# MoE combine rewritten: weighted pair sum on TensorE through diagonal matrices, gating moved to VectorE, expert PSUM tiles merged into two-bank tensors

A Trainium2 kernel in raw Bass, reviewed for correctness before it was run.

## The reference

~~~python
import math
import jax, jax.numpy as jnp
from jax import lax
import numpy as np
D_MODEL = 1024
BATCH = 1
SEQ = 2048
DEPTH = 1
D_MIX = D_MODEL
DN_WIDTH = D_MIX // 2
DN_HEADS = 4
DN_HEAD_DIM = DN_WIDTH // DN_HEADS
DN_CONV = 4
DN_CHUNK = 64
CF_WIDTH = D_MIX - DN_WIDTH
CF_KERNEL = 31
IN_COLS = 4 * DN_WIDTH + 2 * DN_HEADS + 2 * CF_WIDTH
N_GROUPS = 8
EXPERTS_PER_GROUP = 8
N_EXPERTS = N_GROUPS * EXPERTS_PER_GROUP
TOP_K = 2
D_EXPERT = D_MODEL // 2
MOE_BLOCK = 128
EPS = 1e-6
N_MOD = 6
kernel_name = "hybrid_deltanet_conformer_hmoe_block"
F32 = jnp.float32
def rms_norm(x, w):
    xf = x.astype(F32)
    y = xf * lax.rsqrt(jnp.mean(xf * xf, axis=-1, keepdims=True) + EPS)
    return (y * w.astype(F32)).astype(x.dtype)
def layer_norm(x, w, b):
    xf = x.astype(F32)
    mu = jnp.mean(xf, axis=-1, keepdims=True)
    xc = xf - mu
    var = jnp.mean(xc * xc, axis=-1, keepdims=True)
    return (xc * lax.rsqrt(var + EPS) * w.astype(F32) + b.astype(F32)).astype(x.dtype)
def l2norm(x):
    return x * lax.rsqrt(jnp.sum(x * x, axis=-1, keepdims=True) + EPS)
def causal_depthwise_conv(x, w):
    K, C = w.shape
    return lax.conv_general_dilated(
        x, w[:, None, :].astype(x.dtype), window_strides=(1,), padding=[(K - 1, 0)],
        dimension_numbers=("NWC", "WIO", "NWC"), feature_group_count=C)
def gated_delta_rule(q, k, v, g, beta):
    B, S, H, dk = q.shape
    dv = v.shape[-1]
    C = DN_CHUNK
    N = S // C
    def chunks(t):
        t = jnp.moveaxis(t, 2, 1)
        return t.reshape((B, H, N, C) + t.shape[3:])
    q, k, v, g, beta = chunks(q), chunks(k), chunks(v), chunks(g), chunks(beta)
    q = q * (dk ** -0.5)
    g = jnp.cumsum(g, axis=-1)
    causal = jnp.tril(jnp.ones((C, C), dtype=bool))
    strict = jnp.tril(jnp.ones((C, C), dtype=bool), -1)
    decay = jnp.exp(jnp.where(causal, g[..., :, None] - g[..., None, :], -jnp.inf))
    k_beta = k * beta[..., None]
    a = jnp.where(strict, jnp.einsum("bhncd,bhnsd->bhncs", k_beta, k) * decay, 0.0)
    rhs = jnp.concatenate([v * beta[..., None], k_beta * jnp.exp(g)[..., None]], axis=-1)
    sol = lax.linalg.triangular_solve(a, rhs, left_side=True, lower=True, unit_diagonal=True)
    u, w = sol[..., :dv], sol[..., dv:]
    attn = jnp.einsum("bhncd,bhnsd->bhncs", q, k) * decay
    q_g = q * jnp.exp(g)[..., None]
    g_last = g[..., -1]
    k_dec = k * jnp.exp(g_last[..., None] - g)[..., None]
    def step(state, inp):
        u_c, w_c, attn_c, qg_c, kd_c, gl_c = inp
        v_new = u_c - jnp.einsum("bhcd,bhde->bhce", w_c, state)
        o = jnp.einsum("bhcd,bhde->bhce", qg_c, state) + jnp.einsum("bhcs,bhse->bhce", attn_c, v_new)
        state = state * jnp.exp(gl_c)[..., None, None] + jnp.einsum("bhcd,bhce->bhde", kd_c, v_new)
        return state, o
    xs = tuple(jnp.moveaxis(t, 2, 0) for t in (u, w, attn, q_g, k_dec, g_last))
    state0 = jnp.zeros((B, H, dk, dv), F32)
    _, o = lax.scan(step, state0, xs)
    o = jnp.moveaxis(o, 0, 2).reshape(B, H, S, dv)
    return jnp.moveaxis(o, 1, 2)
def hybrid_mixer(h, w_in, dn_conv_w, dn_a_log, dn_dt_bias, dn_norm_w,
                 cf_pw1_b, cf_dw_w, cf_dw_b, cf_ln_w, cf_ln_b, w_out):
    B, S, _ = h.shape
    proj = jnp.einsum("bsd,de->bse", h, w_in)
    qkv, z, b_logit, a_logit, cf_in = jnp.split(
        proj, [3 * DN_WIDTH, 4 * DN_WIDTH, 4 * DN_WIDTH + DN_HEADS, 4 * DN_WIDTH + 2 * DN_HEADS], axis=-1)
    qkv = jax.nn.silu(causal_depthwise_conv(qkv, dn_conv_w))
    q, k, v = jnp.split(qkv.astype(F32), 3, axis=-1)
    q = l2norm(q.reshape(B, S, DN_HEADS, DN_HEAD_DIM))
    k = l2norm(k.reshape(B, S, DN_HEADS, DN_HEAD_DIM))
    v = v.reshape(B, S, DN_HEADS, DN_HEAD_DIM)
    beta = jax.nn.sigmoid(b_logit.astype(F32))
    g = -jnp.exp(dn_a_log.astype(F32)) * jax.nn.softplus(a_logit.astype(F32) + dn_dt_bias.astype(F32))
    o = gated_delta_rule(q, k, v, g, beta)
    zg = jax.nn.silu(z.astype(F32).reshape(B, S, DN_HEADS, DN_HEAD_DIM))
    o = (rms_norm(o, dn_norm_w) * zg).reshape(B, S, DN_WIDTH).astype(h.dtype)
    cf = jax.nn.glu(cf_in + cf_pw1_b, axis=-1)
    cf = causal_depthwise_conv(cf, cf_dw_w) + cf_dw_b
    cf = jax.nn.silu(layer_norm(cf, cf_ln_w, cf_ln_b))
    mixed = jnp.concatenate([o, cf.astype(h.dtype)], axis=-1)
    return jnp.einsum("bsd,de->bse", mixed, w_out)
def hierarchical_moe(h, w_router_group, b_router_group, w_router_expert, b_router_expert,
                     w_gate, w_up, w_down):
    B, S, D = h.shape
    T = B * S
    xt = h.reshape(T, D)
    grp_prob = jax.nn.softmax(jnp.dot(xt, w_router_group).astype(F32) + b_router_group.astype(F32), axis=-1)
    grp_p, grp_idx = lax.top_k(grp_prob, 1)
    exp_logits = (jnp.dot(xt, w_router_expert).astype(F32) + b_router_expert.astype(F32))
    exp_logits = exp_logits.reshape(T, N_GROUPS, EXPERTS_PER_GROUP)
    sel = jnp.take_along_axis(exp_logits, grp_idx[:, :, None], axis=1)[:, 0]
    top_p, top_local = lax.top_k(jax.nn.softmax(sel, axis=-1), TOP_K)
    top_p = top_p / jnp.sum(top_p, axis=-1, keepdims=True)
    weights = grp_p * top_p
    expert_id = grp_idx * EXPERTS_PER_GROUP + top_local
    n_assign = T * TOP_K
    flat_e = expert_id.reshape(-1)
    flat_w = weights.reshape(-1)
    flat_tok = jnp.arange(n_assign, dtype=jnp.int32) // TOP_K
    order = jnp.argsort(flat_e)
    sorted_e = flat_e[order]
    counts = jnp.bincount(flat_e, length=N_EXPERTS)
    padded = (counts + MOE_BLOCK - 1) // MOE_BLOCK * MOE_BLOCK
    start = jnp.cumsum(counts) - counts
    pend = jnp.cumsum(padded)
    pstart = pend - padded
    dest = pstart[sorted_e] + jnp.arange(n_assign, dtype=jnp.int32) - start[sorted_e]
    n_blocks = -(-n_assign // MOE_BLOCK) + N_EXPERTS
    rows = n_blocks * MOE_BLOCK
    row_tok = jnp.zeros((rows,), jnp.int32).at[dest].set(flat_tok[order])
    row_w = jnp.zeros((rows,), F32).at[dest].set(flat_w[order])
    block_start = jnp.arange(n_blocks, dtype=jnp.int32) * MOE_BLOCK
    block_e = jnp.minimum(jnp.sum(pend[None, :] <= block_start[:, None], axis=1), N_EXPERTS - 1)
    def run_block(args):
        tok, e = args
        xb = xt[tok]
        hid = jax.nn.silu(jnp.dot(xb, w_gate[e])) * jnp.dot(xb, w_up[e])
        return jnp.dot(hid, w_down[e])
    y = lax.map(run_block, (row_tok.reshape(n_blocks, MOE_BLOCK), block_e))
    y = y.reshape(rows, D) * row_w[:, None].astype(y.dtype)
    out = jnp.zeros((T, D), y.dtype).at[row_tok].add(y)
    return out.reshape(B, S, D)
def setup_inputs(seed: int = 0) -> dict:
    key = jax.random.key(seed)
    ks = jax.random.split(key, 32)
    L, D = DEPTH, D_MODEL
    nrm = lambda k, shape, s: jax.random.normal(k, shape, F32) * s
    gain = lambda k, shape: 1.0 + 0.02 * jax.random.normal(k, shape, F32)
    dt = jnp.exp(jax.random.uniform(ks[7], (L, DN_HEADS), F32) * (math.log(0.1) - math.log(1e-3)) + math.log(1e-3))
    return {
        "x": nrm(ks[0], (BATCH, SEQ, D), 1.0),
        "c": nrm(ks[1], (BATCH, D), 1.0),
        "w_ada": nrm(ks[2], (L, D, N_MOD * D), 0.5 * D ** -0.5),
        "b_ada": nrm(ks[3], (L, N_MOD * D), 0.02),
        "norm_pre_mix": gain(ks[4], (L, D)),
        "norm_post_mix": gain(ks[5], (L, D)),
        "w_in": nrm(ks[6], (L, D, IN_COLS), D ** -0.5),
        "dn_conv_w": nrm(ks[8], (L, DN_CONV, 3 * DN_WIDTH), DN_CONV ** -0.5),
        "dn_a_log": jnp.log(jax.random.uniform(ks[9], (L, DN_HEADS), F32, 1.0, 16.0)),
        "dn_dt_bias": dt + jnp.log(-jnp.expm1(-dt)),
        "dn_norm_w": gain(ks[10], (L, DN_HEAD_DIM)),
        "cf_pw1_b": nrm(ks[11], (L, 2 * CF_WIDTH), 0.02),
        "cf_dw_w": nrm(ks[12], (L, CF_KERNEL, CF_WIDTH), CF_KERNEL ** -0.5),
        "cf_dw_b": nrm(ks[13], (L, CF_WIDTH), 0.02),
        "cf_ln_w": gain(ks[14], (L, CF_WIDTH)),
        "cf_ln_b": nrm(ks[15], (L, CF_WIDTH), 0.02),
        "w_out": nrm(ks[16], (L, D_MIX, D), D_MIX ** -0.5),
        "norm_pre_ffn": gain(ks[17], (L, D)),
        "norm_post_ffn": gain(ks[18], (L, D)),
        "w_router_group": nrm(ks[19], (L, D, N_GROUPS), D ** -0.5),
        "b_router_group": nrm(ks[20], (L, N_GROUPS), 0.01),
        "w_router_expert": nrm(ks[21], (L, D, N_EXPERTS), D ** -0.5),
        "b_router_expert": nrm(ks[22], (L, N_EXPERTS), 0.01),
        "w_gate": nrm(ks[23], (L, N_EXPERTS, D, D_EXPERT), D ** -0.5),
        "w_up": nrm(ks[24], (L, N_EXPERTS, D, D_EXPERT), D ** -0.5),
        "w_down": nrm(ks[25], (L, N_EXPERTS, D_EXPERT, D), D_EXPERT ** -0.5),
    }
def reference(x, c, w_ada, b_ada, norm_pre_mix, norm_post_mix, w_in, dn_conv_w, dn_a_log, dn_dt_bias,
              dn_norm_w, cf_pw1_b, cf_dw_w, cf_dw_b, cf_ln_w, cf_ln_b, w_out, norm_pre_ffn, norm_post_ffn,
              w_router_group, b_router_group, w_router_expert, b_router_expert, w_gate, w_up, w_down):
    c_act = jax.nn.silu(c)
    for l in range(DEPTH):
        mod = jnp.einsum("bd,de->be", c_act, w_ada[l]) + b_ada[l]
        shift1, scale1, gate1, shift2, scale2, gate2 = jnp.split(mod[:, None, :], N_MOD, axis=-1)
        h = rms_norm(x, norm_pre_mix[l]) * (1.0 + scale1) + shift1
        h = hybrid_mixer(h, w_in[l], dn_conv_w[l], dn_a_log[l], dn_dt_bias[l], dn_norm_w[l],
                         cf_pw1_b[l], cf_dw_w[l], cf_dw_b[l], cf_ln_w[l], cf_ln_b[l], w_out[l])
        x = x + gate1 * rms_norm(h, norm_post_mix[l])
        h = rms_norm(x, norm_pre_ffn[l]) * (1.0 + scale2) + shift2
        h = hierarchical_moe(h, w_router_group[l], b_router_group[l], w_router_expert[l], b_router_expert[l],
                             w_gate[l], w_up[l], w_down[l])
        x = x + gate2 * rms_norm(h, norm_post_ffn[l])
    return x
_drawn_inputs = setup_inputs
def setup_inputs(seed=0):
    import zlib
    import numpy as np
    out = dict(_drawn_inputs(seed))
    spreads = {}
    factors = {'cf_ln_b': 2.693, 'norm_post_ffn': 8.0, 'b_router_expert': 2.887}
    for name, (base, spread) in spreads.items():
        noise = np.random.default_rng([zlib.crc32(name.encode()), seed]).standard_normal(out[name].shape)
        drawn = base * np.exp(spread * noise) if base else spread * noise
        out[name] = __import__('jax').numpy.asarray(drawn.astype(out[name].dtype))
    for name, factor in factors.items():
        out[name] = (out[name] * factor).astype(out[name].dtype)
    return out
~~~

## The kernel before

This version passed the check below.

Parts that the change does not touch are left out, as marked.

~~~python
from contextlib import ExitStack
import numpy as np
import concourse.bass as bass
from concourse import mybir
from concourse.alu_op_type import AluOpType as ALU
P = 128
SEQ, D = 2048, 1024
NCH = SEQ // P
KD = D // P
HEADS, HD = 4, 128
DNW = HEADS * HD
CFW = D - DNW
CFG = CFW // P
DNT, CFT = 4, 31
QKVG = 3 * DNW // P
ZH = (DNW + 2 * HEADS) // 2
COL_Z, COL_BA, COL_CFA, COL_CFB = 3 * DNW, 4 * DNW, 4 * DNW + 2 * HEADS, 4 * DNW + 2 * HEADS + CFW
IN_COLS = COL_CFB + CFW
LEVELS = 7
NG, EPG = 8, 8
NE = NG * EPG
NR = NG + NE
DE = 512
KE = DE // P
EPS = 1e-6
ROOT_D = float(D) ** 0.5
HB = P // 2
PAIRS = NE // 2
GROUPS, EACH = 11, 4
FULL = 9
LONG, SHORT = 2 * GROUPS, EACH * GROUPS
POS = LONG + SHORT
SHORTS = [j for j in range(SHORT) if j < EACH * FULL or j % EACH != EACH - 1]
QB = P // 4
STEPS = 2 * SEQ // HB + GROUPS + len(SHORTS) - GROUPS
I_START = POS
I_SHORT = I_START + LONG + 1
I_STEP = I_SHORT + SHORT
I_COLS = I_STEP + STEPS + 1
INV = LEVELS - 2
ADA = 6 * D // 512
ADA_FIRST = 4
PT = 32
RANK_BITS, STEP_BITS, WIDTH_BITS = 11, 7, 2
AT_STEP, AT_WIDTH, AT_ROW = 1 << RANK_BITS, 1 << (RANK_BITS + STEP_BITS), 1 << (RANK_BITS + STEP_BITS + WIDTH_BITS)
FREE_ROW = 1 << 14
SCRATCH = "Internal"
F32, BF16, I32, U32 = mybir.dt.float32, mybir.dt.bfloat16, mybir.dt.int32, mybir.dt.uint32
ACT = mybir.ActivationFunctionType
AXX = mybir.AxisListType.X
CH_C, CH_NPRE, CH_NFFN = 0, KD, 2 * KD
CH_DNW = 3 * KD
CH_CFB = CH_DNW + QKVG * DNT
CH_CFW = CH_CFB + 2 * CFG
CH_DWB = CH_CFW + CFG * CFT
CH_LNW, CH_LNB = CH_DWB + CFG, CH_DWB + 2 * CFG
CH_COLS = CH_DWB + 3 * CFG
C_ID, C_UI, C_US, C_LS, C_ONE, C_LV = 0, 1, 2, 3, 4, 5
C_MATS = 5 + LEVELS
R_ADA, R_NPM, R_NPF = 0, 6 * D, 7 * D
R_DNN = 8 * D
R_ALOG, R_DT, R_RB = R_DNN + HD, R_DNN + HD + HEADS, R_DNN + HD + 2 * HEADS
R_COLS = R_RB + NR
BK = P // 2
BLOCKS = [(h, half) for h in range(HEADS) for half in range(2)]
SWAPPED = {1: (), 2: (2, 3), 3: (1, 3), 4: (2, 3), 5: (1, 3), 6: ()}
# ... lines 67 to 77 left out
def in_turns(src, dst):
    way = lambda b: (side_at(src, *b), side_at(dst, *b))
    rank = {b: sum(way(o) == way(b) for o in BLOCKS[:n]) for n, b in enumerate(BLOCKS)}
    return sorted(BLOCKS, key=lambda b: (rank[b], way(b)[0] ^ way(b)[1], way(b)[0]))
def over_cols(ap, n):
    return ap.unsqueeze(2).to_broadcast([ap.shape[0], ap.shape[1], n])
def over_heads(ap, n):
    return ap.unsqueeze(1).to_broadcast([ap.shape[0], n, ap.shape[1]])
def build_mixer(nc, t, dram):
    sems = []
    with ExitStack() as own:
        def sb(name, shape, dt=F32):
            return own.enter_context(nc.sbuf_tensor(name, shape, dt))
        def sem(name):
            sems.append(nc.alloc_semaphore(name))
# ... lines 93 to 110 left out
        KD_, KX = sb("K_diag", [P, HEADS, BK]), sb("K_cross", [P, HEADS, BK])
        AT = [sb("A_level0", [P, HEADS, BK]), sb("A_level1", [P, HEADS, BK])]
        Q, NT = sb("Q", [P, HEADS, BK]), sb("NT", [P, 2, 4 * BK])
        M, S = sb("M", [P, HEADS, P]), sb("S", [P, HEADS, P])
# ... lines 115 to 141 left out
        def ps(name, shape):
            return own.enter_context(nc.psum_tensor(name, shape, F32))
# ... lines 144 to 203 left out
        WIN_PARTS = ((COL_CFA, COL_CFA + CFW), (COL_CFB, COL_CFB + CFW), (0, DNW), (DNW, 2 * DNW),
                     (2 * DNW, 3 * DNW), (COL_Z, COL_BA + 2 * HEADS))
        def chunk(ap, i):
            return ap[bass.ds(i, 1)].rearrange("o p d -> (o p) d")
        ITEMS = ((COL_CFA, 1, cfa_ps, v_evac, 0), (COL_CFB, 0, cfb_ps, z_evac, 0),
# ... lines 209 to 213 left out
        def _(sp):
# ... lines 215 to 240 left out
            for n, (first, last) in enumerate(WIN_PARTS):
# ... lines 242 to 244 left out
                if n == 5:
                    sp.wait_ge(ada_ps, 4)
                sp.dma_start(t.win[:, :, first:last], dram["w_in"][:, :, first:last]).then_inc(win_in[n], 16)
            for n in range(ADA_FIRST, ADA):
                load_ada(n)
# ... lines 250 to 266 left out
        def _(pe):
# ... lines 268 to 296 left out
            def front_transposes(j):
# ... lines 298 to 302 left out
                mm.then_inc(xnT_ps, 1)
            def project(j, first, last):
                for g in range(first, last):
                    col, bank, written, reader, same = ITEMS[g // 4]
# ... lines 307 to 453 left out
            def head_transposes(i):
# ... lines 455 to 457 left out
                mm.then_inc(oT_ps, 1)
            def project_out(i, first, last):
                if first:
                    pe.wait_ge(cf_ready, i + 1)
                    pe.wait_ge(h2T_ready, i)
                else:
                    pe.wait_ge(oT_ready, i + 1)
                if isinstance(i, int) and i == 0:
                    pe.wait_ge(wout_in[1 if first else 0], 16)
                    pe.wait_ge(sum_read, ADA)
                for half in range(2):
                    for k in range(first, last):
                        mm = pe.matmul(wide[:, half * 512:(half + 1) * 512], mixT[:, k, :],
                                       t.wout[:, k, half * 512:(half + 1) * 512], start=(k == HEADS), stop=(k == HEADS - 1))
                if not first:
                    mm.then_inc(mix_ps, 1)
            def router_transposes(i):
                pe.wait_ge(h2n_ready, i + 1)
                hv = h2n[:].rearrange("p (q k) -> p k q", k=KD)
                for k in range(KD):
                    mm = pe.transpose(wideT[:, k, :], hv[:, k, :], ident)
                mm.then_inc(h2T_ps, 1)
            def router(i, lns):
# ... lines 481 to 545 left out
            pe.wait_ge(adab_in, 48)
            pe.matmul(ada_sum[:, 0:2 * KD], barow, ident[0:2 * KD, 0:2 * KD], start=True, stop=True).then_inc(adab_ps, 1)
            ada(0)
            front_transposes(0)
# ... lines 550 to 576 left out
        def _(act):
            def front_ss(j):
                act.wait_ge(x_loaded, 16 * (j + 1))
                act.wait_ge(x_rstd, j)
                act.activation(junk[:], xin[:], ACT.Square, accum_out=ss0).then_inc(x_ss, 1)
            def front_hT(j, first=0, last=KD):
                act.wait_ge(xnT_ps, j + 1)
                act.wait_ge(z_ps, j)
                for k in range(first, last):
                    ins = act.activation(hT[:, k, :], pj[1 - k // 4][:, k % 4, :], ACT.Identity, bias=t.B1[:, k:k + 1],
                                         scale=t.A1[:, k:k + 1])
                if last == KD:
                    ins.then_inc(hT_ready, 1)
            def front_glu_a(j):
                act.wait_ge(cfa_ps, j + 1)
                act.wait_ge(halo_cf, j + 1)
                for g in range(CFG):
                    ins = act.activation(cfpre[:, g, CFT - 1:], pj[1][:, g, :], ACT.Identity, bias=t.halfb[:, g:g + 1], scale=0.5)
                ins.then_inc(cfa_evac, 1)
            def front_glu_b(j):
                act.wait_ge(cfb_ps, j + 1)
                act.wait_ge(glu_done, j)
                for g in range(CFG):
                    ins = act.activation(glut[:, g, :], pj[0][:, g, :], ACT.Tanh,
                                         bias=t.halfb[:, CFG + g:CFG + g + 1], scale=0.5)
                ins.then_inc(cfb_evac, 1)
            def front_qkv(j, n, written, evac):
# ... lines 604 to 608 left out
            def front_z(j):
# ... lines 610 to 612 left out
                znf = zn[:].rearrange("p h c -> p (h c)")
                act.activation(znf[:, 0:ZH], pjf[0][:, 0:ZH], ACT.Silu)
                act.activation(znf[:, ZH:DNW], pjf[1][:, 0:DNW - ZH], ACT.Silu)
                act.copy(bar, pjf[1][:, DNW - ZH:ZH]).then_inc(z_evac, 1)
            def front_gates(j):
# ... lines 618 to 631 left out
            def qkv(i):
                act.wait_ge(dn_tap, 12 * (i + 1))
                act.wait_ge(oS_ps, i)
                act.activation(qkvT[:], cv[:], ACT.Silu).then_inc(qkv_act, 1)
                act.wait_ge(qkv_act, i + 1)
                act.activation(sq[:], qkvT[:, 0:HEADS, :], ACT.Square).then_inc(qk_sq, 1)
            def key_squares(i):
                act.wait_ge(kr_ps, i + 1)
# ... lines 640 to 643 left out
                for h in range(HEADS):
                    ins = act.activation(tmp[:, h, :], krow[:, h, :], ACT.Square, accum_out=ssk[:, h:h + 1])
                ins.then_inc(ssk_ready, 1)
            def ln_square(i):
                act.wait_ge(xc_ready, i + 1)
                act.wait_ge(ssq_ps, i + 1)
                act.activation(lnsq, xc[:], ACT.Square).then_inc(xc_sq, 1)
            def ln_act(i):
                act.wait_ge(cfn_ready, i + 1)
                act.wait_ge(lg_ps, i)
                for g in range(CFG):
                    ins = act.activation(mixT[:, HEADS + g, :], xc[:, g, :], ACT.Silu,
                                         bias=t.chp[:, CH_LNB + g:CH_LNB + g + 1],
                                         scale=t.chp[:, CH_LNW + g:CH_LNW + g + 1])
                ins.then_inc(cf_ready, 1)
            def first_evac(i):
# ... lines 660 to 680 left out
            def last_p_evac(i):
                act.wait_ge(p6_ps, i + 1)
                act.wait_ge(n6_ps, i)
                act.activation(P6[rows(1), :, :], b5[rows(1), 0:2, :].rearrange("p a (b c) -> p (a b) c", b=2),
                               ACT.Copy, scale=-1.0).then_inc(p6_ready, 1)
            def last_n_evac(i):
                act.wait_ge(n6_ps, i + 1)
# ... lines 688 to 694 left out
            def mix_squares(i):
                act.wait_ge(mix_ps, i + 1)
                act.activation(junk[:], wide[:], ACT.Square, accum_out=ss1).then_inc(mix_ss, 1)
            def x1_squares(i):
                act.wait_ge(x1_ready, i + 1)
                act.activation(junk[:], x1[:], ACT.Square, accum_out=ss2).then_inc(x1_ss, 1)
            def h2(i):
                act.wait_ge(h2T_ps, i + 1)
                for k in range(KD):
                    ins = act.activation(mixT[:, k, :], wideT[:, k, :], ACT.Identity, bias=t.B2[:, k:k + 1],
                                         scale=t.A2[:, k:k + 1])
                ins.then_inc(h2T_ready, 1)
            def ada_evac(n):
# ... lines 708 to 771 left out
            act.wait_ge(params_in, 32)
            act.activation(cact[:], t.chp[:, CH_C:CH_C + KD], ACT.Silu).then_inc(c_silu, 1)
            front_ss(0)
            ada_evac(0)
# ... lines 776 to 811 left out
        def _(pool):
# ... lines 813 to 878 left out
            def ln_rstd(i):
# ... lines 880 to 882 left out
                pool.wait_ge(lnr_ps, i)
                pool.tensor_tensor(lnd, ident, lnr[:].to_broadcast([P, P]), ALU.mult).then_inc(lnd_ready, 1)
            def state(i):
                pool.wait_ge(kS_ps, i + 1)
# ... lines 887 to 944 left out
        def _(dve):
# ... lines 946 to 956 left out
            def front_glu(j):
# ... lines 958 to 961 left out
                dve.scalar_tensor_tensor(new, glut[:], 1.0, new, ALU.add, ALU.mult).then_inc(glu_done, 1)
            def cf_rounds(j, first, last):
                for r in range(first, last):
                    if r == 0:
                        dve.wait_ge(glu_done, j + 1)
# ... lines 967 to 1072 left out
            def output(i):
# ... lines 1074 to 1083 left out
                dve.tensor_reduce(oss, o2[:], AXX, ALU.add).then_inc(o_ss, 1)
            def gate(i):
                dve.wait_ge(o_rs, i + 1)
                dve.tensor_tensor(o1[:], o1[:], over_cols(orr, P), ALU.mult).then_inc(o_scaled, 1)
# ... lines 1088 to 1102 left out
            def logits(i):
                dve.wait_ge(lg_ps, i + 1)
                dve.wait_ge(lg_out, 16 * i)
                dve.tensor_tensor(lgs[:], m_lg, t.rbias[:], ALU.add).then_inc(lg_ready, 1)
            o2_ready, o_scaled, scale_biased = sem("o2_ready"), sem("o_scaled"), sem("scale_biased")
            def ada_read(n):
                dve.wait_ge(sum_ps, n + 1)
# ... lines 1110 to 1136 left out
            def turn(i, before, front, ahead):
# ... lines 1138 to 1179 left out
                if front:
                    dn_conv(j, 2, v_evac)
                gate(i)
                if front:
                    front_ba(j)
# ... lines 1185 to 1187 left out
            LATE, FIRST_LATE = 27, 20
            dve.memset(bias, 0.0).then_inc(bias_cleared, 1)
            dve.wait_ge(params_in, 32)
            dve.tensor_reduce(selc[:], ident[:, 0:P:PT], AXX, ALU.add).then_inc(selc_set, 1)
            for l in range(INV + 1):
                dve.tensor_copy(t.cst[rows(1), C_LV + l, 0:BK], t.cst[rows(1), C_LV + l, BK:P])
# ... lines 1194 to 1239 left out
MATS = ("w_gate", "w_up", "w_down")
# ... lines 1241 to 1253 left out
def build_routing(nc, r, t, dram):
    with ExitStack() as own:
        def sb(name, shape, dt=F32):
            return own.enter_context(nc.sbuf_tensor(name, shape, dt))
        def sem(name):
            return t.ctx.enter_context(nc.semaphore(name))
# ... lines 1260 to 1282 left out
        rk = own.enter_context(nc.psum_tensor("rank_ps", [P, NCH * NE], F32))
        ip = own.enter_context(nc.psum_tensor("info_ps", [P, 512], F32))
        cb = own.enter_context(nc.psum_tensor("count_ps", [P, 512], F32))
        tb = own.enter_context(nc.psum_tensor("table_ps", [P, 512], F32))
        cn, ccol, nr, basr = cb[:, 0:NE], cb[0:NE, NE:NE + 1], cb[:, 2 * NE:2 * NE + POS], cb[:, 4 * NE:5 * NE]
        loaded, step, shifted, gexp, need_e2, e2, m_ready, rank_ps, perm_ready, order_ps, diag_ready, base_ps = map(
            sem, ("route_in", "route_step", "group_shifted", "group_exp", "gap_ready", "gap_exp", "choices_ready",
                  "rank_ps", "perm_ready", "order_ps", "diag_ready", "base_ps"))
        where_ready, row_made, step_made, table_ps = map(sem, ("where_ready", "row_made", "step_made", "table_ps"))
        info_ready, ready = sem("info_ready"), sem("route_ready")
        begun_ready, short_ps = sem("begun_ready"), sem("short_ps")
        block = own.enter_context(nc.Block())
        @block.sync
        def _(sp):
# ... lines 1297 to 1312 left out
        def _(pool):
# ... lines 1314 to 1322 left out
            pool.indirect_dma_start(out=r.xg[:], out_offset=None, in_=dram["h2"],
                                    in_offset=bass.IndirectOffsetOnAxis(ap=r.gcol[:], axis=0),
                                    bounds_check=SEQ - 1, oob_is_err=False).then_inc(r.x_in, 16)
            pool.wait_ge(r.x_in, 16)
# ... lines 1327 to 1358 left out
        def _(dve):
# ... lines 1360 to 1400 left out
            G = lg[:, :, 0:NG]
            E = lg[:, :, NG:NR].rearrange("p t (g e) -> p t g e", g=NG)
# ... lines 1403 to 1488 left out
            dve.wait_ge(e2, 1)
            then(dve.scalar_tensor_tensor(gs[:], ew[:], 1.0, gs[:], ALU.add, ALU.mult))
            then(dve.reciprocal(r.wts[:, :, 0], gs[:]))
            then(dve.tensor_tensor(r.wts[:, :, 1], r.wts[:, :, 0], ew[:], ALU.mult))
            dve.wait_ge(info_ready, 4)
            dve.wait_ge(table_ps, 1)
            then(dve.tensor_scalar(free[:], tb[:, 0:STEPS + 2], 0.0, float(FREE_ROW + 1), ALU.is_equal, ALU.mult))
            then(dve.scalar_tensor_tensor(r.ids[:].bitcast(I32), tb[:, 0:STEPS + 2], -1.0, free[:], ALU.add, ALU.add))
            dve.tensor_scalar(r.tok[:].bitcast(I32), r.ids[:].bitcast(I32), 1, None,
                              ALU.logical_shift_right).then_inc(ready, 1)
            dve.wait_ge(ready, 1)
def build_experts_and_combine(nc, r, t, dram):
    with ExitStack() as own:
        def sb(name, shape, dt=F32):
            return own.enter_context(nc.sbuf_tensor(name, shape, dt))
        def sem(name):
            return t.ctx.enter_context(nc.semaphore(name))
        xg, xT = r.xg, sb("xT", [P, KD, P])
        hs, hT = sb("hid", [P, DE]), sb("hidT", [P, KE, P])
        y = sb("y", [P, D])
        gcol, scol = r.gcol, sb("scatter_rows", [P, 1], U32)
        gate, up = (own.enter_context(nc.psum_tensor(n, [P, DE], F32)) for n in ("gate_ps", "up_ps"))
        xp = [own.enter_context(nc.psum_tensor(f"xT{n}_ps", [P, 4, P], F32)) for n in range(2)]
        hp = own.enter_context(nc.psum_tensor("hidT_ps", [P, KE, P], F32))
        yp = [own.enter_context(nc.psum_tensor(f"y{n}_ps", [P, 512], F32)) for n in range(2)]
        cleared, gcol_set, x_in = r.cleared, r.gcol_set, r.x_in
        (scol_set, y_out, xT_ps, xT_ready, gate_done, up_done, silu_done, hid_ready,
         hidT_done, hidT_ready, y0_done, y1_done, y0_ready, y1_ready) = map(sem, (
            "scatter_rows_set", "y_out", "xT_done", "xT_ready", "gate_done",
            "up_done", "silu_done", "hid_ready", "hidT_done", "hidT_ready", "y0_done", "y1_done", "y0_ready",
            "y1_ready"))
        y_done, y_ready = (y0_done, y1_done), (y0_ready, y1_ready)
        G2, hp2 = sb("G2", [P, D]), sb("half_pow2", [P, 2])
        css, cvar, crs = (sb(n, [P, NCH]) for n in ("css", "cvar", "crs"))
        junk2 = xT[:].rearrange("p k c -> p (k c)")
        spare = [r.longgu[1][:], r.longdn[1][:], r.shortgu[:, 1], r.shortdn[:, 1], r.shortgu[:, 0]]
        yy = [flat[:, n:n + 2 * D].rearrange("p (k d) -> p k d", k=2)
              for flat in (ap.rearrange("p k f -> p (k f)") for ap in spare) for n in range(0, flat.shape[1], 2 * D)]
        npf = yy[-1][:, 0, :]
        x1_homes = [ap.rearrange("p k f -> p (k f)").rearrange("p (n d) -> p n d", d=D)
                    for ap in (r.longgu[0][:], r.longdn[0][:], r.shortdn[:, 0])]
        x1 = [home[:, n, :] for home in x1_homes for n in range(home.shape[1])]
        g2_in, g2_scaled, hp_set, x1_in, first, moe, ss_done, var_done, rs_done, scaled, added, stored = map(sem, (
            "g2_in", "g2_scaled", "half_pow_set", "x1_in", "first_weighted", "moe_ready", "c_ss", "c_var", "c_rstd",
            "c_scaled", "c_added", "c_stored"))
        y_in = [sem(f"cy_in{n}") for n in range(NCH)]
        yd = dram["y"].rearrange("(n p k) d -> n p k d", p=P, k=2)
        x1d = dram["x1"].rearrange("(n p) d -> p n d", p=P)
        od = dram["out"].rearrange("o (n p) d -> (o n) p d", p=P)
        ident = t.cst[:, C_ID, :]
        SIDES = ((slice(0, QB), (slice(QB, HB), slice(HB, HB + QB), slice(HB + QB, P))), (slice(0, HB), (slice(HB, P),)))
        def start_of(eng, a):
            return eng.value_load(r.info[0:1, bass.ds(a + I_START, 1)], min_val=0, max_val=STEPS)
        def end_of(eng, a):
            return eng.value_load(r.info[0:1, bass.ds(a + (I_START + 1), 1)], min_val=1, max_val=STEPS)
        def steps_of(eng):
            return eng.value_load(r.info[0:1, I_START + LONG:I_START + LONG + 1], min_val=LONG, max_val=STEPS)
        block = own.enter_context(nc.Block())
        @block.sync
        def _(sp):
            freed = (gate_done, up_done, y1_done)
            def short_behind(n, following, behind, v):
                end = sp.value_load(r.info[0:1, bass.ds(following + I_SHORT, 1)], min_val=1, max_val=STEPS)
                short = short_expert(sp, r, behind)
                for m in range(3):
# ... lines 1554 to 1563 left out
            for n in range(2 * regular, len(SHORTS) - 2):
                short_behind(n, SHORTS[n + 1], SHORTS[n + 2], n % 2)
            def load_x1(n, first):
                sp.dma_start(x1_homes[n], x1d[:, first:first + x1_homes[n].shape[1], :]).then_inc(x1_in, 16)
            sp.wait_ge(y1_done, end_of(sp, LONG - 2))
            load_x1(0, 0)
            load_x1(1, KD)
            sp.wait_ge(y1_done, sp.value_load(r.info[0:1, I_SHORT + SHORTS[-1]:I_SHORT + SHORTS[-1] + 1], min_val=1, max_val=STEPS))
            load_x1(2, KD + KE)
            sp.dma_start(G2[:], dram["g2"].to_broadcast([P, D])).then_inc(g2_in, 16)
            sp.dma_start(npf, dram["rows"][:, R_NPF:R_NPF + D].to_broadcast([P, D])).then_inc(g2_in, 16)
            for m in range(3):
                sp.wait_ge(r.short_in[m], 16 * len(SHORTS))
            sp.wait_ge(y_out, 16 * steps_of(sp))
            for n in range(NCH):
                if n == NCH - 1:
                    sp.wait_ge(g2_scaled, 1)
                sp.dma_start(yy[n], yd[n]).then_inc(y_in[n], 16)
            for n in range(NCH):
                sp.wait_ge(added, n + 1)
                sp.dma_start(od[n], yy[n][:, 0, :]).then_inc(stored, 16)
            sp.wait_ge(stored, 16 * NCH)
        @block.gpsimd
        def _(pool):
            steps = steps_of(pool)
            def gather(s):
                pool.wait_ge(x_in, 16 * s)
                pool.wait_ge(xT_ps, 2 * s)
                pool.tensor_copy(gcol[:], r.tok[:, bass.ds(s, 1)]).then_inc(gcol_set, 1)
                pool.wait_ge(gcol_set, s + 1)
                pool.wait_ge(cleared, 1)
                pool.indirect_dma_start(out=xg[:], out_offset=None, in_=dram["h2"],
                                        in_offset=bass.IndirectOffsetOnAxis(ap=gcol[:], axis=0),
                                        bounds_check=s + (SEQ - 1), oob_is_err=False).then_inc(x_in, 16)
            def scatter(s):
                pool.wait_ge(y_out, 16 * s)
                pool.tensor_copy(scol[:], r.ids[:, bass.ds(s, 1)]).then_inc(scol_set, 1)
                pool.wait_ge(scol_set, s + 1)
                pool.wait_ge(y0_ready, s + 1)
                pool.wait_ge(y1_ready, s + 1)
                pool.wait_ge(cleared, 1)
                pool.indirect_dma_start(out=dram["y"], out_offset=bass.IndirectOffsetOnAxis(ap=scol[:], axis=0),
                                        in_=y[:], in_offset=None,
                                        bounds_check=s + (2 * SEQ - 1), oob_is_err=False).then_inc(y_out, 16)
            gather(1)
            with pool.Fori(0, steps) as s:
                gather(s + 2)
                scatter(s)
            pool.memset(hp2[:, 0:1], -0.5)
            pool.memset(hp2[:, 1:2], D * EPS).then_inc(hp_set, 1)
            pool.wait_ge(x_in, 16 * (steps + 2))
            pool.wait_ge(y_out, 16 * steps)
            pool.wait_ge(hp_set, 1)
            pool.wait_ge(g2_scaled, 1)
            for n in range(NCH):
                c = slice(n, n + 1)
                pool.wait_ge(moe, n + 1)
                pool.tensor_tensor(yy[n][:, 1, :], yy[n][:, 0, :], G2[:], ALU.mult).then_inc(scaled, 1)
                pool.wait_ge(ss_done, n + 1)
                pool.tensor_tensor(cvar[:, c], css[:, c], hp2[:, 1:2], ALU.add).then_inc(var_done, 1)
                pool.wait_ge(var_done, n + 1)
                pool.tensor_tensor(crs[:, c], cvar[:, c], hp2[:, 0:1], ALU.pow).then_inc(rs_done, 1)
        @block.tensor
        def _(pe):
            def x_transposes(s, half):
                if half == 0:
                    pe.wait_ge(x_in, 16 * (s + 1))
                    pe.wait_ge(xT_ready, s)
                xv = xg[:].rearrange("p (q k) -> p k q", k=KD)
                for k in range(4 * half, 4 * half + 4):
                    mm = pe.transpose(xp[half][:, k % 4, :], xv[:, k, :], ident)
                mm.then_inc(xT_ps, 1)
            def gate_up(s, u, v, m):
                out, before, done = ((gate, silu_done, gate_done), (up, hid_ready, up_done))[m]
                if m == 0:
                    pe.wait_ge(xT_ready, s + 1)
                pe.wait_ge(before, s)
                short_side, long_sides = SIDES[u]
                for k in range(KD):
                    for side in long_sides:
                        pe.matmul(out[side, :], xT[:, k, side], r.longgu[u][:, m * KD + k, :], start=(k == 0), stop=(k == KD - 1))
                    w = r.shortgu[:, bass.ds(v, 1), m * KD + k, :].rearrange("p o f -> p (o f)")
                    mm = pe.matmul(out[short_side, :], xT[:, k, short_side], w, start=(k == 0), stop=(k == KD - 1))
                mm.then_inc(done, 1)
            def hid_transposes(s):
                pe.wait_ge(hid_ready, s + 1)
                pe.wait_ge(hidT_ready, s)
                hv = hs[:].rearrange("p (q k) -> p k q", k=KE)
                for k in range(KE):
                    mm = pe.transpose(hp[:, k, :], hv[:, k, :], ident)
                mm.then_inc(hidT_done, 1)
            def down(s, u, v, half):
                pe.wait_ge(hidT_ready, s + 1)
                pe.wait_ge(y_ready[half], s)
                cols = slice(half * 512, (half + 1) * 512)
                short_side, long_sides = SIDES[u]
                for k in range(KE):
                    for side in long_sides:
                        pe.matmul(yp[half][side, :], hT[:, k, side], r.longdn[u][:, k, cols], start=(k == 0), stop=(k == KE - 1))
                    w = r.shortdn[:, bass.ds(v, 1), k, cols].rearrange("p o f -> p (o f)")
                    mm = pe.matmul(yp[half][short_side, :], hT[:, k, short_side], w, start=(k == 0), stop=(k == KE - 1))
                mm.then_inc(y_done[half], 1)
            x_transposes(0, 0)
            x_transposes(0, 1)
            def landed(m, i, u, j):
                pe.wait_ge(r.long_in[m][u], 16 * (i + 1))
                pe.wait_ge(r.short_in[m], 16 * (j + 1))
            with pe.Fori(0, LONG // 2) as i:
                for u in range(2):
                    first, end = start_of(pe, 2 * i + u), end_of(pe, 2 * i + u)
                    with pe.Fori(first, end) as s:
                        j = pe.value_load(r.info[0:1, bass.ds(s + I_STEP, 1)], min_val=0, max_val=len(SHORTS) - 1)
                        v = j % 2
                        landed(0, i, u, j)
                        gate_up(s, u, v, 0)
                        landed(1, i, u, j)
                        gate_up(s, u, v, 1)
                        x_transposes(s + 1, 0)
                        hid_transposes(s)
                        x_transposes(s + 1, 1)
                        landed(2, i, u, j)
                        down(s, u, v, 0)
                        down(s, u, v, 1)
        @block.scalar
        def _(act):
            def x_evac(s):
                act.wait_ge(xT_ps, 2 * (s + 1))
                act.wait_ge(up_done, s)
                for k in range(KD):
                    ins = act.activation(xT[:, k, :], xp[k // 4][:, k % 4, :], ACT.Identity,
                                         bias=t.B2[:, k:k + 1], scale=t.A2[:, k:k + 1])
                ins.then_inc(xT_ready, 1)
            def silu(s):
                act.wait_ge(gate_done, s + 1)
                act.wait_ge(hidT_done, s)
                act.activation(hs[:], gate[:], ACT.Silu).then_inc(silu_done, 1)
            def hid_evac(s):
                act.wait_ge(hidT_done, s + 1)
                act.wait_ge(y1_done, s)
                act.copy(hT[:], hp[:]).then_inc(hidT_ready, 1)
            def steps_of_expert(i, u):
                with act.Fori(start_of(act, 2 * i + u), end_of(act, 2 * i + u)) as s:
                    silu(s)
                    hid_evac(s)
                    x_evac(s + 1)
            def long_behind(i, u):
                end, long = end_of(act, 2 * i + u), long_expert(act, r, 2 * i + u + 2)
                act.wait_ge(gate_done, end)
                load_long(act, r, dram, 0, long, u)
                act.wait_ge(up_done, end)
                load_long(act, r, dram, 1, long, u)
                act.wait_ge(y1_done, end)
                load_long(act, r, dram, 2, long, u)
            x_evac(0)
            with act.Fori(0, LONG // 2 - 1) as i:
                for u in range(2):
                    steps_of_expert(i, u)
                    long_behind(i, u)
            for u in range(2):
                steps_of_expert(LONG // 2 - 1, u)
            for u in range(2):
                for m in range(3):
                    act.wait_ge(r.long_in[m][u], 16 * (LONG // 2))
            def weigh_first(n):
                act.wait_ge(y_in[n], 16)
                act.activation(yy[n][:, 0, :], yy[n][:, 0, :], ACT.Identity, scale=r.wts[:, n, 0:1]).then_inc(first, 1)
            weigh_first(0)
            for n in range(NCH):
                if n + 1 < NCH:
                    weigh_first(n + 1)
                act.wait_ge(moe, n + 1)
                if n > 0:
                    act.wait_ge(ss_done, n)
                act.activation(junk2, yy[n][:, 0, :], ACT.Square, accum_out=css[:, n:n + 1]).then_inc(ss_done, 1)
        @block.vector
        def _(dve):
            steps = steps_of(dve)
            with dve.Fori(0, steps) as s:
                dve.wait_ge(up_done, s + 1)
                dve.wait_ge(silu_done, s + 1)
                dve.tensor_tensor(hs[:], hs[:], up[:], ALU.mult).then_inc(hid_ready, 1)
                for half in range(2):
                    dve.wait_ge(y_done[half], s + 1)
                    dve.wait_ge(y_out, 16 * s)
                    dve.tensor_copy(y[:, half * 512:(half + 1) * 512], yp[half][:]).then_inc(y_ready[half], 1)
            dve.wait_ge(g2_in, 32)
            dve.scalar_tensor_tensor(G2[:], G2[:], ROOT_D, npf, ALU.mult, ALU.mult).then_inc(g2_scaled, 1)
            def weigh_second(n):
                dve.wait_ge(first, n + 1)
                dve.scalar_tensor_tensor(yy[n][:, 0, :], yy[n][:, 1, :], r.wts[:, n, 1:2], yy[n][:, 0, :], ALU.mult,
                                         ALU.add).then_inc(moe, 1)
            weigh_second(0)
            weigh_second(1)
            for n in range(NCH):
                if n + 2 < NCH:
                    weigh_second(n + 2)
                dve.wait_ge(scaled, n + 1)
                dve.wait_ge(rs_done, n + 1)
                dve.wait_ge(x1_in, 48)
                dve.scalar_tensor_tensor(yy[n][:, 0, :], yy[n][:, 1, :], crs[:, n:n + 1], x1[n], ALU.mult,
                                         ALU.add).then_inc(added, 1)
class Tiles:
    pass
def build(nc, dram):
    with ExitStack() as ctx:
        def sb(where, name, shape, dt=F32):
            return where.enter_context(nc.sbuf_tensor(name, shape, dt))
        t, r = Tiles(), Tiles()
        t.ctx = ctx
        t.cst = sb(ctx, "cst", [P, C_MATS, P])
        t.A2, t.B2 = sb(ctx, "A2", [P, KD]), sb(ctx, "B2", [P, KD])
        with ExitStack() as mix:
            t.A1, t.B1 = sb(mix, "A1", [P, KD]), sb(mix, "B1", [P, KD])
            t.chp = sb(mix, "chp", [P, CH_COLS])
            t.G1 = sb(mix, "G1", [P, D])
            t.dnn = sb(mix, "dnn", [P, HD])
            t.gaterow, t.babias = sb(mix, "gaterow", [P, 2 * HEADS]), sb(mix, "babias", [P, 2 * HEADS])
# ... lines 1781 to 1786 left out
        r.info = sb(ctx, "info", [1, I_COLS], I32)
        r.wts = sb(ctx, "wts", [P, NCH, 2])
        r.long_in = [[ctx.enter_context(nc.semaphore(f"long_{n}{u}")) for u in range(2)] for n in ("gate", "up", "down")]
        r.short_in = [ctx.enter_context(nc.semaphore(f"short_{n}")) for n in ("gate", "up", "down")]
        r.cleared, r.gcol_set, r.x_in = (ctx.enter_context(nc.semaphore(n)) for n in ("xg_cleared", "gather_rows_set", "x_in"))
        with ExitStack() as wts:
            r.xg, r.gcol = sb(wts, "xg", [P, D]), sb(wts, "gather_rows", [P, 1], U32)
            r.longgu, r.longdn = [sb(wts, "longgu0", [P, 2 * KD, DE])], [sb(wts, "longdn0", [P, KE, D])]
            r.shortgu, r.shortdn = sb(wts, "shortgu", [P, 2, 2 * KD, DE]), sb(wts, "shortdn", [P, 2, KE, D])
            build_routing(nc, r, t, dram)
            r.longgu.append(sb(wts, "longgu1", [P, 2 * KD, DE]))
            r.longdn.append(sb(wts, "longdn1", [P, KE, D]))
            build_experts_and_combine(nc, r, t, dram)
def _constants():
# ... lines 1801 to 1813 left out
def kernel(**inputs):
# ... lines 1815 to 1835 left out
    for n, v in feeds.items():
        v = np.ascontiguousarray(v)
        arrays[f"in_{n}_dram"] = v
        dram[n] = nc.dram_tensor(f"in_{n}_dram", v.shape, mybir.dt.from_np(v.dtype), kind="ExternalInput").ap()
    for n, shape, dt in (("x1", (SEQ, D), F32), ("h2", (SEQ, D), F32), ("y", (2 * SEQ, D), F32),
                         ("lg", (NCH, P, NR), F32), ("g2", (1, D), F32), ("table", (P * (STEPS + 2), 1), U32)):
        dram[n] = nc.dram_tensor(f"{n}_dram", shape, dt, kind=SCRATCH).ap()
    dram["out"] = nc.dram_tensor("out_0_dram", (1, SEQ, D), F32, kind="ExternalOutput").ap()
# ... lines 1844 to 1847 left out
~~~

## The change

The final combine forms each token's weighted sum of its two expert rows with two accumulating matmuls against diagonal weight matrices, instead of one ScalarE pass and one VectorE pass. The gate, transpose and down-projection PSUM tiles become three two-bank tensors, which the combine rotates as matmul outputs. ScalarE builds the diagonals in the retired `hid` and `hidT` buffers, four sets deep, and takes the row sums of squares straight from PSUM. VectorE takes over the multiplication by `G2` from GpSimd, which keeps only the small reciprocal-root work.

~~~diff
--- before.py
+++ after.py
@@ -1506,12 +1506,14 @@
         xg, xT = r.xg, sb("xT", [P, KD, P])
         hs, hT = sb("hid", [P, DE]), sb("hidT", [P, KE, P])
         y = sb("y", [P, D])
         gcol, scol = r.gcol, sb("scatter_rows", [P, 1], U32)
-        gate, up = (own.enter_context(nc.psum_tensor(n, [P, DE], F32)) for n in ("gate_ps", "up_ps"))
-        xp = [own.enter_context(nc.psum_tensor(f"xT{n}_ps", [P, 4, P], F32)) for n in range(2)]
+        gu_ps, x_ps, y_ps = (own.enter_context(nc.psum_tensor(n, [P, 2, DE], F32)) for n in ("gate_up_ps", "xT_ps", "y_ps"))
+        gate, up = gu_ps[:, 0, :], gu_ps[:, 1, :]
+        xp = [x_ps[:, n, :].rearrange("p (k c) -> p k c", k=4) for n in range(2)]
         hp = own.enter_context(nc.psum_tensor("hidT_ps", [P, KE, P], F32))
-        yp = [own.enter_context(nc.psum_tensor(f"y{n}_ps", [P, 512], F32)) for n in range(2)]
+        yp = [y_ps[:, n, :] for n in range(2)]
+        moe_ps = [gu_ps, x_ps, y_ps]
         cleared, gcol_set, x_in = r.cleared, r.gcol_set, r.x_in
         (scol_set, y_out, xT_ps, xT_ready, gate_done, up_done, silu_done, hid_ready,
          hidT_done, hidT_ready, y0_done, y1_done, y0_ready, y1_ready) = map(sem, (
             "scatter_rows_set", "y_out", "xT_done", "xT_ready", "gate_done",
@@ -1519,18 +1521,20 @@
             "y1_ready"))
         y_done, y_ready = (y0_done, y1_done), (y0_ready, y1_ready)
         G2, hp2 = sb("G2", [P, D]), sb("half_pow2", [P, 2])
         css, cvar, crs = (sb(n, [P, NCH]) for n in ("css", "cvar", "crs"))
+        diags = [[ap[:, n:n + P] for n in range(k, k + 2 * P, P)] for ap in (hs[:], hT[:].rearrange("p k c -> p (k c)"))
+                 for k in (0, 2 * P)]
         junk2 = xT[:].rearrange("p k c -> p (k c)")
         spare = [r.longgu[1][:], r.longdn[1][:], r.shortgu[:, 1], r.shortdn[:, 1], r.shortgu[:, 0]]
         yy = [flat[:, n:n + 2 * D].rearrange("p (k d) -> p k d", k=2)
               for flat in (ap.rearrange("p k f -> p (k f)") for ap in spare) for n in range(0, flat.shape[1], 2 * D)]
         npf = yy[-1][:, 0, :]
         x1_homes = [ap.rearrange("p k f -> p (k f)").rearrange("p (n d) -> p n d", d=D)
                     for ap in (r.longgu[0][:], r.longdn[0][:], r.shortdn[:, 0])]
         x1 = [home[:, n, :] for home in x1_homes for n in range(home.shape[1])]
-        g2_in, g2_scaled, hp_set, x1_in, first, moe, ss_done, var_done, rs_done, scaled, added, stored = map(sem, (
-            "g2_in", "g2_scaled", "half_pow_set", "x1_in", "first_weighted", "moe_ready", "c_ss", "c_var", "c_rstd",
+        g2_in, g2_scaled, hp_set, x1_in, diag_set, moe, ss_done, var_done, rs_done, scaled, added, stored = map(sem, (
+            "g2_in", "g2_scaled", "half_pow_set", "x1_in", "diag_set", "moe_ready", "c_ss", "c_var", "c_rstd",
             "c_scaled", "c_added", "c_stored"))
         y_in = [sem(f"cy_in{n}") for n in range(NCH)]
         yd = dram["y"].rearrange("(n p k) d -> n p k d", p=P, k=2)
         x1d = dram["x1"].rearrange("(n p) d -> p n d", p=P)
@@ -1613,13 +1617,10 @@
             pool.memset(hp2[:, 1:2], D * EPS).then_inc(hp_set, 1)
             pool.wait_ge(x_in, 16 * (steps + 2))
             pool.wait_ge(y_out, 16 * steps)
             pool.wait_ge(hp_set, 1)
-            pool.wait_ge(g2_scaled, 1)
             for n in range(NCH):
                 c = slice(n, n + 1)
-                pool.wait_ge(moe, n + 1)
-                pool.tensor_tensor(yy[n][:, 1, :], yy[n][:, 0, :], G2[:], ALU.mult).then_inc(scaled, 1)
                 pool.wait_ge(ss_done, n + 1)
                 pool.tensor_tensor(cvar[:, c], css[:, c], hp2[:, 1:2], ALU.add).then_inc(var_done, 1)
                 pool.wait_ge(var_done, n + 1)
                 pool.tensor_tensor(crs[:, c], cvar[:, c], hp2[:, 0:1], ALU.pow).then_inc(rs_done, 1)
@@ -1683,8 +1684,19 @@
                         x_transposes(s + 1, 1)
                         landed(2, i, u, j)
                         down(s, u, v, 0)
                         down(s, u, v, 1)
+            pe.wait_ge(xT_ready, steps_of(pe) + 1)
+            for n in range(NCH):
+                pe.wait_ge(diag_set, 2 * (n + 1))
+                pe.wait_ge(y_in[n], 16)
+                if n > 2:
+                    pe.wait_ge(scaled, n - 2)
+                for half in range(2):
+                    for k in range(2):
+                        mm = pe.matmul(moe_ps[n % 3][:, half, :], diags[n % 4][k], yy[n][:, k, half * 512:(half + 1) * 512],
+                                       start=(k == 0), stop=(k == 1))
+                mm.then_inc(moe, 1)
         @block.scalar
         def _(act):
             def x_evac(s):
                 act.wait_ge(xT_ps, 2 * (s + 1))
@@ -1695,9 +1707,9 @@
                 ins.then_inc(xT_ready, 1)
             def silu(s):
                 act.wait_ge(gate_done, s + 1)
                 act.wait_ge(hidT_done, s)
-                act.activation(hs[:], gate[:], ACT.Silu).then_inc(silu_done, 1)
+                act.activation(hs[:], gate, ACT.Silu).then_inc(silu_done, 1)
             def hid_evac(s):
                 act.wait_ge(hidT_done, s + 1)
                 act.wait_ge(y1_done, s)
                 act.copy(hT[:], hp[:]).then_inc(hidT_ready, 1)
@@ -1723,41 +1735,42 @@
                 steps_of_expert(LONG // 2 - 1, u)
             for u in range(2):
                 for m in range(3):
                     act.wait_ge(r.long_in[m][u], 16 * (LONG // 2))
-            def weigh_first(n):
-                act.wait_ge(y_in[n], 16)
-                act.activation(yy[n][:, 0, :], yy[n][:, 0, :], ACT.Identity, scale=r.wts[:, n, 0:1]).then_inc(first, 1)
-            weigh_first(0)
+            def weigh(n):
+                for k in range(2):
+                    act.activation(diags[n % 4][k], ident, ACT.Identity, scale=r.wts[:, n, k:k + 1]).then_inc(diag_set, 1)
+            act.wait_ge(y1_done, steps_of(act))
+            for n in range(4):
+                weigh(n)
             for n in range(NCH):
-                if n + 1 < NCH:
-                    weigh_first(n + 1)
                 act.wait_ge(moe, n + 1)
                 if n > 0:
                     act.wait_ge(ss_done, n)
-                act.activation(junk2, yy[n][:, 0, :], ACT.Square, accum_out=css[:, n:n + 1]).then_inc(ss_done, 1)
+                act.activation(junk2, moe_ps[n % 3][:].rearrange("p k c -> p (k c)"), ACT.Square,
+                               accum_out=css[:, n:n + 1]).then_inc(ss_done, 1)
+                if n + 4 < NCH:
+                    weigh(n + 4)
         @block.vector
         def _(dve):
             steps = steps_of(dve)
             with dve.Fori(0, steps) as s:
                 dve.wait_ge(up_done, s + 1)
                 dve.wait_ge(silu_done, s + 1)
-                dve.tensor_tensor(hs[:], hs[:], up[:], ALU.mult).then_inc(hid_ready, 1)
+                dve.tensor_tensor(hs[:], hs[:], up, ALU.mult).then_inc(hid_ready, 1)
                 for half in range(2):
                     dve.wait_ge(y_done[half], s + 1)
                     dve.wait_ge(y_out, 16 * s)
-                    dve.tensor_copy(y[:, half * 512:(half + 1) * 512], yp[half][:]).then_inc(y_ready[half], 1)
+                    dve.tensor_copy(y[:, half * 512:(half + 1) * 512], yp[half]).then_inc(y_ready[half], 1)
             dve.wait_ge(g2_in, 32)
             dve.scalar_tensor_tensor(G2[:], G2[:], ROOT_D, npf, ALU.mult, ALU.mult).then_inc(g2_scaled, 1)
-            def weigh_second(n):
-                dve.wait_ge(first, n + 1)
-                dve.scalar_tensor_tensor(yy[n][:, 0, :], yy[n][:, 1, :], r.wts[:, n, 1:2], yy[n][:, 0, :], ALU.mult,
-                                         ALU.add).then_inc(moe, 1)
-            weigh_second(0)
-            weigh_second(1)
+            def gate_moe(n):
+                dve.wait_ge(ss_done, n + 1)
+                dve.tensor_tensor(yy[n][:, 1, :], moe_ps[n % 3][:].rearrange("p k c -> p (k c)"), G2[:], ALU.mult).then_inc(scaled, 1)
+            gate_moe(0)
             for n in range(NCH):
-                if n + 2 < NCH:
-                    weigh_second(n + 2)
+                if n + 1 < NCH:
+                    gate_moe(n + 1)
                 dve.wait_ge(scaled, n + 1)
                 dve.wait_ge(rs_done, n + 1)
                 dve.wait_ge(x1_in, 48)
                 dve.scalar_tensor_tensor(yy[n][:, 0, :], yy[n][:, 1, :], crs[:, n:n + 1], x1[n], ALU.mult,
~~~

## The check

The check is the build for the chip, then a run in the instruction-level simulator with its race detector on. The run must end, and the outputs must be finite and agree with the reference within bounds. The ways it can end:

A. it passes
B. a data race: two accesses to the same memory (SBUF, PSUM or DRAM) that nothing orders, a PSUM bank conflict among them
C. a semaphore race: a wait that different increments can meet, or an increment or clear that is not ordered with a wait and can change what the wait sees
D. deadlock or hang: instructions wait on each other for ever, whether the build finds the cycle, the simulator stops, or the run times out
E. NaN or inf turns up in an output or on the way
F. wrong values: finite, but they differ from the reference by more than the check allows
G. a read of memory that was never written or still holds another tile's data, or an access out of bounds
H. the build refuses the kernel: no space, an operand or instruction that the hardware rules do not allow, or a check of the builder such as low-precision accumulation
I. the chip stops the program with an error

## The review, before the run

**Least trusted place: `G2` on VectorE.** VectorE writes it with `dve.scalar_tensor_tensor(G2[:], G2[:], ROOT_D, npf, ...).then_inc(g2_scaled, 1)`. Before the change the first reader was GpSimd, behind `pool.wait_ge(g2_scaled, 1)`. That wait is deleted, and `gate_moe(0)` now reads `G2[:]` as the very next VectorE instruction, behind only `dve.wait_ge(ss_done, n + 1)`.

Tracing `ss_done` ≥ 1 backwards:
- It comes from Square(0) on ScalarE, after `moe` ≥ 1.
- `moe` comes from TensorE, after `diag_set` ≥ 2, `xT_ready` and `y_in[0]`.
- `y_in[0]` comes from a load issued after `y_out` reached 16·steps. That rests on VectorE's `y_ready` increments, which precede the `G2` write.

No link carries `g2_scaled`. Its one remaining waiter is SP at `n == NCH - 1`, which reaches only `y_in[15]`. The read-after-write on `G2` therefore rests on VectorE program order alone. The Trainium skill's VectorE page says the pipeline drain does not make a same-engine read-after-write safe.

The kernel itself treats such pairs as needing a wait. Examples are `act.wait_ge(qkv_act, i + 1)` right after ScalarE's own increment, `pool.wait_ge(hp_set, 1)`, and `dve.wait_ge(scaled, n + 1)` before `yy[n][:, 1, :]` is read back. `gate_moe(1)` also comes before the first own-engine wait, `scaled` ≥ 1. In practice `G2` is probably finished long before, so the values would likely be right, but a happens-before detector should object.

**PSUM reuse: safe.**
- `gu_ps` (n=0): the last reads of gate and up end in `silu_done` and `hid_ready`, and TensorE waited for `hid_ready` in `hid_transposes`.
- `x_ps` (n=1): `pe.wait_ge(xT_ready, steps_of(pe) + 1)` covers `x_evac(steps)`. ScalarE makes exactly steps+1 increments.
- `y_ps` (n=2): `y_in[2]` follows the last scatter, which waited for both `y_ready` semaphores.
- n>2: `scaled` ≥ n−2 means `gate_moe(n-3)` is done. That instruction had waited for Square(n−3), so both readers are covered.
- Two, two, one and two banks make seven. Each matmul output stays in one bank, and concurrent readers use different members of `moe_ps`.

**Diagonals: safe.** `hs` and `hT` hold 512 columns each, giving four sets of two 128-column blocks. ScalarE first waits for `y1_done` ≥ steps, after TensorE's last reads of both. `weigh(n + 4)` overwrites set n%4 after `moe` ≥ n+1. Each `weigh` increments `diag_set` twice, matching `2 * (n + 1)`, for 32 in total.

**`yy` and `junk2`: safe.** TensorE reads both rows of `yy[n]`. `gate_moe(n)` overwrites row 1 only after `ss_done`, which implies `moe`. The output write to row 0 follows `scaled`. `junk2` aliases `xT`; Square(0) follows `x_evac(steps)` through `xT_ready` and `moe`, and later squares wait for `ss_done`.

**Progress: no cycle found.** TensorE fills three outputs freely. n=3 needs `scaled` 1, which needs only Square(0). VectorE's `gate_moe(n+1)` needs TensorE's n+1, which needs `scaled` n−1, already issued. The load of `yy[15]` needs `g2_scaled`, which VectorE signals before it waits for any `ss_done`.

**Semaphores.** `scaled`, `moe`, `diag_set` and `ss_done` each have one incrementing engine. The waits on runtime counts use the same kind of expression as existing waits.

**Shapes and numerics: safe.** The diagonal is symmetric, so the stationary transpose does no harm. Each output is w0·y0 + w1·y1 plus exact zeros, provided the rows are finite. VectorE takes one PSUM input in `gate_moe`. A 1024-column PSUM read already occurs in `mix_squares`. The `sqrt(D)`, `D * EPS` and power algebra is unchanged. Slicing `gate`, `up`, `xp` and `yp` as views gives the former shapes.

Chances: A 0.18, B 0.74, C 0.02, D 0.01, E 0.01, F 0.01, G 0.01, H 0.02, I 0.00.

Forecast: B.

## The result

The version failed with a data race.

~~~text
RaceCondition: Single-core race (core 0)
READ(G2) without proper synchronization with prior op WRITE(G2) which is DVE instruction #3675, but this READ is only synchronized with DVE instructions through #3674.
Prior Instruction I-6958 : DVE TensorScalarPtr wait:S[g2_in]>=32 out=[dt.float32@G2_set:[[1024, 128], [1, 1024]]] in=[dt.float32@G2_set:[[1024, 128], [1, 1024]], 32, dt.float32@shortgu_set+6144:[[16384, 128], [1, 1024]]] op0=AluOpType.mult reverse0=False op1=AluOpType.mult reverse1=False apply_transpose=False is_tensor_scalar_addr=False is_scalar_tensor_tensor=True is_tensor_tensor_scan=False negate_second_output=False  update:S[g2_scaled]++1
Current Instruction I-6960 : DVE TensorTensor wait:S[c_ss]>=1 out=[dt.float32@longgu1_set+1024:[[8192, 128], [1, 1024]]] in=[dt.float32@gate_up_ps_set:[[1024, 128], [1, 1024]], dt.float32@G2_set:[[1024, 128], [1, 1024]]] op=AluOpType.mult  update:S[c_scaled]++1
~~~

## The repair

A later version passed the same check. Against the failing version:

~~~diff
--- before.py
+++ after.py
@@ -1760,18 +1760,19 @@
                 for half in range(2):
                     dve.wait_ge(y_done[half], s + 1)
                     dve.wait_ge(y_out, 16 * s)
                     dve.tensor_copy(y[:, half * 512:(half + 1) * 512], yp[half]).then_inc(y_ready[half], 1)
             dve.wait_ge(g2_in, 32)
             dve.scalar_tensor_tensor(G2[:], G2[:], ROOT_D, npf, ALU.mult, ALU.mult).then_inc(g2_scaled, 1)
             def gate_moe(n):
                 dve.wait_ge(ss_done, n + 1)
                 dve.tensor_tensor(yy[n][:, 1, :], moe_ps[n % 3][:].rearrange("p k c -> p (k c)"), G2[:], ALU.mult).then_inc(scaled, 1)
+            dve.wait_ge(g2_scaled, 1)
             gate_moe(0)
             for n in range(NCH):
                 if n + 1 < NCH:
                     gate_moe(n + 1)
                 dve.wait_ge(scaled, n + 1)
                 dve.wait_ge(rs_done, n + 1)
                 dve.wait_ge(x1_in, 48)
                 dve.scalar_tensor_tensor(yy[n][:, 0, :], yy[n][:, 1, :], crs[:, n:n + 1], x1[n], ALU.mult,
                                          ALU.add).then_inc(added, 1)
~~~

## Why

**The lines.** VectorE scales `G2` in place with `dve.scalar_tensor_tensor(G2[:], G2[:], ROOT_D, npf, ALU.mult, ALU.mult).then_inc(g2_scaled, 1)`. The change moved the first use of that result onto VectorE itself. `gate_moe(0)` multiplies `moe_ps[0]` by `G2[:]` and waits only with `dve.wait_ge(ss_done, n + 1)`. The old consumer was GpSimd, guarded by `pool.wait_ge(g2_scaled, 1)`. That wait was deleted with the GpSimd multiply, and no wait took its place on VectorE.

**How the message comes about.** The tool's prior instruction is the scaling: it waits for `g2_in` ≥ 32, writes all 1024 columns of `G2` and increments `g2_scaled`. Its current instruction is `gate_moe(0)`: it waits for `c_ss` ≥ 1, the name of `ss_done`, and reads all of `G2`. What that wait proves can be followed backwards:

- `ss_done` = 1 comes from ScalarE's Square(0), which waited for `moe` ≥ 1.
- `moe` = 1 comes from TensorE, which waited for `diag_set`, `y_in[0]` and `xT_ready`.
- `y_in[0]` belongs to a load that SP issues after `sp.wait_ge(y_out, 16 * steps_of(sp))`.
- The last `y_out` belongs to a scatter that waited for `y0_ready` and `y1_ready`, which VectorE raised in its step loop, ahead of the scaling.

So the chain returns to VectorE work that precedes the scaling and stops there. This agrees with the message: the write is DVE instruction #3675, and the read is synchronised only through #3674, one short. VectorE program order does not close the gap for the detector.

`gate_moe(1)` has the same hole. It comes ahead of the first `dve.wait_ge(scaled, n + 1)`, and `ss_done` ≥ 2 carries no `g2_scaled` either. The wait on `g2_scaled` that remained is SP's, before the load of `yy[15]`. It protects `npf`, which lies in that buffer, and of the semaphores that SP raises for other engines only `y_in[15]` comes behind it.

**The repair.** The one added line, `dve.wait_ge(g2_scaled, 1)`, stands between the scaling and `gate_moe(0)`. The semaphore is incremented on completion of the scaling, once, so a value of 1 means the write is done. All sixteen `gate_moe` reads come later in VectorE's queue and are covered by the single wait. It is a cure and not a silencing, because it waits for the producer's own completion. It adds no deadlock: the producer stands earlier in the same queue and depends on nothing behind the wait. The repair holds no other change, and the later version passed the same check.

Deleting the GpSimd wait was not wrong in itself, since GpSimd no longer reads `G2`. What was missing was its counterpart on the new reader.

**Not settled.** The result printed for the failing run is this report alone, so it does not show whether the numbers would have been right. The message does not say which code line #3674 is; code order suggests the last copy of the step loop.

## On a chip

Harm cannot be excluded but looks unlikely, and no chip run is shown. The Trainium skill's VectorE page reports stale reads on trn2 between two consecutive VectorE instructions with no semaphore, including the tail of a tile just written. Here the wait on `ss_done` would normally give the scaling ample time. Even if the read followed the write directly, it would start at column 0 and reach the tail about a thousand elements later, so it is not the tail case that was measured.

## The review in hindsight

The review chose B and named the exact pair of accesses. The deciding step was tracing what `ss_done` ≥ 1 proves, back through `moe`, `y_in[0]` and `y_out` to VectorE's `y_ready`, and concluding "No link carries `g2_scaled`." The tool's "only synchronized with DVE instructions through #3674" says the same.

It got there by asking where the deleted `pool.wait_ge(g2_scaled, 1)` had gone when the reader changed engine. It did not let program order on one engine stand in for a wait, and it used the kernel's own habit, such as `dve.wait_ge(scaled, n + 1)` before reading back VectorE's own result, as evidence. It also noted that `gate_moe(1)` is exposed, which the message does not show but the code does. No real flaw stands out.

## What to carry to other kernels

When an operation moves from one engine to another, list the waits the old engine held for each operand and find each one again on the new engine, or a wait there whose chain covers it, as `ss_done` covers the old wait on `moe` here. If the new engine is also the producer, a wait that covers the producer's completion, or an explicit drain, is still needed: VectorE program order does not order a read after a write, for this race detector or, by the skill's VectorE page, on trn2. A wait on a different semaphore counts if its chain passes through the increment of the producer or, for a compute producer, of a compute instruction behind it on the producing engine, so follow it back link by link.
